# A change to a kernel

A Trainium2 kernel in Tile. Each change is traced through the code before it is run; then its result is given, and at the end why.

## The inputs

From the reference program:

~~~python
D_MODEL = 1024
BATCH = 1
SEQ = 256
DEPTH = 2
N_MIXERS = 2
N_POOL_LAYERS = (DEPTH + 1) // 2
N_DN_LAYERS = DEPTH // 2
RMS_EPS = 1e-6
POOL_WINDOWS = (2, 4, 8, 16)
POOL_GROUPS = len(POOL_WINDOWS)
POOL_GROUP_DIM = D_MODEL // POOL_GROUPS
DN_HEAD_DIM = 128
DN_HEADS = D_MODEL // DN_HEAD_DIM
DN_KEY_DIM = DN_HEADS * DN_HEAD_DIM
DN_CONV = 4
DN_CHUNK = 64
DN_IN_DIM = 4 * DN_KEY_DIM + 2 * DN_HEADS
DENSE_FF = 2816
N_EXPERTS = 8
TOP_K = 2
EXPERT_FF = 3584
DEPTH_2 = 1
MEM_LEN = 256
HD = 64
SB_HEADS = 8
FOX_HEADS = 8
MEM_HEADS = 4
MEM_HD = 128
D_SB = SB_HEADS * HD
D_FOX = FOX_HEADS * HD
D_MEM = MEM_HEADS * MEM_HD
N_BRANCH = 3
D_FF = 4 * D_MODEL
BLOCK_Q = 128
EPS = 1e-6
NEG_INF = -1e30
SPLITS = (D_SB, D_SB, D_SB, D_FOX, D_FOX, D_FOX, FOX_HEADS, D_MEM, N_BRANCH * D_MODEL)
D_IN = sum(SPLITS)
_drawn_inputs = setup_inputs
def setup_inputs(seed=0):
    out = dict(first_inputs(seed))
    for name, value in second_inputs(seed + 1).items():
        if name != "x":
            out[name + "_2"] = value
    return out
def setup_inputs(seed=0):
    import zlib
    import numpy as np
    out = dict(_drawn_inputs(seed))
    spreads = {}
    factors = {'g_mix_norm_2': 5.423,
     'g_mem_norm_2': 8.0,
     'g_fox_q_2': 8.0,
     'g_fox_k_2': 8.0,
     'g_mem_q_2': 8.0,
     'g_mem_k_2': 8.0,
     'g_mlp_norm_2': 9.36}
    for name, (base, spread) in spreads.items():
        noise = np.random.default_rng([zlib.crc32(name.encode()), seed]).standard_normal(out[name].shape)
        drawn = base * np.exp(spread * noise) if base else spread * noise
        out[name] = __import__('jax').numpy.asarray(drawn.astype(out[name].dtype))
    for name, factor in factors.items():
        out[name] = (out[name] * factor).astype(out[name].dtype)
    return out
~~~

## The kernel

This version passes the check below. Parts that the changes do not touch are left out, as marked.

~~~python
import math
from contextlib import ExitStack, contextmanager, nullcontext
import numpy as np
import concourse.bass as bass
import concourse.tile as tile
from concourse import mybir
from concourse._compat import with_exitstack
F32 = mybir.dt.float32
F32R = mybir.dt.float32r
BF16 = mybir.dt.bfloat16
I32 = mybir.dt.int32
AF = mybir.ActivationFunctionType
OP = mybir.AluOpType
AX = mybir.AxisListType
PSUM = bass.MemoryType.PSUM
# ... lines 16 to 84 left out
        u += [tblk(w, OFF_SBQ + b * 128), tblk(w, OFF_SBK + b * 128)]
    u += nat(OFF_SBV)
    for c0 in (OFF_FQ, OFF_FK, OFF_FV, OFF_MQ):
        u += nat(c0)
    u += branch(0, "w_branch_sb_2")
    u += branch(1, "w_branch_fox_2")
    u += branch(2, "w_branch_mem_2")
    u += [nrow("w_out_2", k, 0, D) for k in range(KD)]
    u += ffn_units(16, lambda i: [tblk("w_ff_up_2", (2 * i + r) * 128) for r in range(2)],
                   "w_ff_down_2")
    return u
def unit_cols(u):
    kind = u[1]
    if kind == "t":
        return u[3] * u[4]
    if kind == "n":
        return u[4] * u[5]
    if kind == "g":
        return 512
    return u[5]
def pack_tiles(units, cap, first=()):
    tiles, cur, n = [], [], 0
    for u in units:
        c = unit_cols(u)
        if n + c > (first[len(tiles)] if len(tiles) < len(first) else cap):
            tiles.append((cur, n))
            cur, n = [], 0
        cur.append(u)
        n += c
    tiles.append((cur, n))
    return tiles
def lay_unit(inp, u):
    w = inp[u[0]][0]
    kind = u[1]
    if kind == "t":
        _, _, c0, k, n = u
        return w[:k * 128, c0:c0 + n].reshape(k, 128, n).transpose(1, 0, 2).reshape(128, k * n)
    if kind == "n":
        _, _, r0, c0, n, k = u
        return w[r0 * 128:(r0 + k) * 128, c0:c0 + n].reshape(k, 128, n).transpose(1, 0, 2).reshape(128, k * n)
    if kind == "g":
        return w[u[2]].reshape(2, 128, 256).transpose(1, 0, 2).reshape(128, 512)
    _, _, e, r, c0, n = u
    return w[e, r * 128:(r + 1) * 128, c0:c0 + n]
def lay_stream(inp, units, cap, first=()):
    tiles = pack_tiles(units, cap, first)
    out = np.empty(128 * sum(n for _, n in tiles), np.float32)
    o = 0
    for us, n in tiles:
        blk = out[o:o + 128 * n].reshape(128, n)
        c = 0
        for u in us:
            m = unit_cols(u)
            blk[:, c:c + m] = lay_unit(inp, u)
            c += m
        o += 128 * n
    return out
def const_cols():
    p = np.arange(128)[:, None]
    f = np.arange(128)[None, :]
    parts = {}
    parts["ident"] = (p == f)
    parts["tri"] = (p <= f)
    parts["tris"] = (p < f)
    parts["low"] = (p >= f)
    parts["ones"] = np.ones((128, 128))
    parts["ones2"] = (p // 64 == f // 64)
    parts["negi"] = np.where(p <= f, 0.0, NEG)
    parts["negs"] = np.where(p < f, 0.0, NEG)
    parts["negc"] = np.where(p >= f, 0.0, NEG)
    parts["iota"] = f + 0 * p
    for s in (1, 2, 4, 8, 16, 32, 64):
        parts["lv%d" % s] = ((p // s) == (f // s) + 1) & ((p // (2 * s)) == (f // (2 * s)))
    parts["m1t"] = ((f // 1) == (p // 1) + 1) & ((p // 2) == (f // 2))
    parts["lt8"] = np.broadcast_to((np.arange(8)[None, :] < np.arange(8)[:, None]).reshape(1, 64), (128, 64))
    icnt = np.zeros((128, 8))
    for g, w in enumerate((2, 4, 8, 16)):
        for t in range(2):
            icnt[:, t * 4 + g] = 1.0 / np.minimum(np.arange(t * 128, t * 128 + 128) + 1, w)
    parts["icnt"] = icnt
# ... lines 165 to 172 stand in the diff
    out = np.zeros((128, 4, 2, 256), np.float32)
    for g, w in enumerate((2, 4, 8, 16)):
        cnt = np.minimum(t + 1, w)
        for sc in range(2):
            d = t - (s + sc * 128)
            out[:, g, sc] = ((d >= 0) & (d < w)) * 1.0 - (d == 0) * cnt
    return out.reshape(128, 2048)
def small_cols(inp):
    parts = {}
    parts["conv"] = inp["dn_conv_w"][0].reshape(4, 24, 128).transpose(2, 1, 0).reshape(128, 96)
    parts["ng"] = inp["dn_norm_g"][0].reshape(128, 1)
    fq = inp["g_fox_q_2"][0]
    fk = inp["g_fox_k_2"][0]
    parts["fqg"] = np.concatenate([fq, fq]).reshape(128, 1)
    parts["fkg"] = np.concatenate([fk, fk]).reshape(128, 1)
    parts["mqg"] = inp["g_mem_q_2"][0].reshape(128, 1)
    parts["mkg"] = inp["g_mem_k_2"][0].reshape(128, 1)
    parts["rw"] = inp["moe_router_w"][0].reshape(KD, 128, NE).transpose(1, 0, 2).reshape(128, KD * NE)
    for n, a in (("dtb", "dn_dt_bias"), ("alog", "dn_a_log"), ("rb", "moe_router_b"), ("bf", "b_forget_2")):
        parts[n] = np.broadcast_to(inp[a][0].reshape(1, 8), (128, 8))
    return parts
SMALL_COLS = [("conv", 96), ("ng", 1), ("fqg", 1), ("fkg", 1), ("mqg", 1), ("mkg", 1),
              ("dtb", 8), ("alog", 8), ("rb", 8), ("bf", 8), ("rw", 64)]
def lay_inputs(inputs):
    inp = {k: np.asarray(v) for k, v in inputs.items()}
    rows = np.stack([inp["norm_mix_g"][0], inp["norm_ffn_g"][0], inp["norm_mix_g"][1], inp["norm_ffn_g"][1],
                     inp["final_norm_g"], inp["pool_scale"][0], inp["g_mem_norm_2"][0],
                     inp["g_mix_norm_2"][0], inp["g_mlp_norm_2"][0]])
    sm = small_cols(inp)
    return {
        "x": np.ascontiguousarray(inp["x"][0]),
        "mem": np.ascontiguousarray(inp["mem_2"][0]),
        "rows": np.ascontiguousarray(rows),
        "g0": np.ascontiguousarray(inp["norm_mix_g"][0].reshape(KD, 128).T),
        "small": np.ascontiguousarray(np.concatenate([sm[n] for n, _ in SMALL_COLS], axis=1)),
        "cst": np.concatenate([v for v in const_cols().values()], axis=1),
        "band": band_const(),
        "slots": slot_const(),
        "w_first": lay_stream(inp, plan_first(), RAW_D),
        "w_moe": lay_stream(inp, plan_moe(), RAW_M),
        "w_second": lay_stream(inp, plan_second(), RAW_D),
    }
CH = [(r, c) for r in range(2) for c in range(2)]
def cs(c):
    return slice(c * 128, (c + 1) * 128)
class Stream:
    def __init__(self, kb, units, src, cap, first=()):
        self.kb, self.src, self.cap = kb, src, cap
        self.raw = None
        self.tiles = pack_tiles(units, cap, first)
        self.units = units
        self.where = []
        for i, (us, n) in enumerate(self.tiles):
            c = 0
            for u in us:
                self.where.append((i, c))
                c += unit_cols(u)
        self.offs = [0]
        for _, n in self.tiles:
            self.offs.append(self.offs[-1] + n)
        self.loaded = {}
        self.next_load = 0
        self.i = 0
    def pool(self, i):
        return self.raw[i % len(self.raw)] if isinstance(self.raw, list) else self.raw
    def load(self, pieces=1):
        i = self.next_load
        if i >= len(self.tiles):
            return
        n = self.tiles[i][1]
        r = self.pool(i).tile([128, self.cap], F32, name="raw")
        step = n // pieces
        for c in range(0, n, step):
            ap = bass.AP(tensor=self.src.tensor, offset=self.src.offset + self.offs[i] * 128 + c,
                         ap=[[n, 128], [1, step]])
            self.kb.nc.sync.dma_start(r[:, c:c + step], ap)
        self.loaded[i] = r
        self.next_load += 1
    def plain(self, expect=None):
        u = self.units[self.i]
        assert expect is None or u[0] == expect, (u, expect)
        t, c = self.where[self.i]
        self.i += 1
        while self.next_load <= t:
            self.load()
        return self.loaded[t][:, c:c + unit_cols(u)]
    def nxt(self, expect=None, gain=None):
        nc = self.kb.nc
        n = unit_cols(self.units[self.i])
        raw = self.plain(expect)
        hi = self.kb.wsp.tile([128, 1024], F32R, name="whi")
        lo = self.kb.wsp.tile([128, 1024], F32R, name="wlo")
        with self.kb.held():
            if gain is None:
                nc.scalar.copy(hi[:, :n], raw)
                nc.vector.tensor_tensor(lo[:, :n], raw, hi[:, :n].bitcast(F32), op=OP.subtract)
            else:
                nc.scalar.activation(hi[:, :n], raw, AF.Copy, scale=gain)
                nc.vector.scalar_tensor_tensor(lo[:, :n], raw, gain, hi[:, :n].bitcast(F32),
                                               op0=OP.mult, op1=OP.subtract)
        return hi, lo
class Slab:
    def __init__(self, pool):
        self.t = pool.tile([128, RAW_M], F32, name="raw")
        self.end, self.tags = 0, {}
    def tile(self, shape, dtype, name, tag=None, bufs=1):
        n = int(np.prod(shape[1:]))
        spots = self.tags.setdefault(tag or name, [])
        if len(spots) < bufs:
            spots.append(self.end)
            self.end += n
            assert self.end <= RAW_M
        else:
            spots.append(spots.pop(0))
        a = self.t[:, spots[-1]:spots[-1] + n]
        if dtype != F32:
            a = a.bitcast(dtype)
        if len(shape) == 3:
            a = a.rearrange("p (a b) -> p a b", a=shape[1])
        return a
class KB:
    def __init__(self, ctx, tc, I, out):
        self.ctx, self.tc, self.I, self.out = ctx, tc, I, out
        self.nc = tc.nc
        self.r, self.sts, self.sqs = {}, {}, {}
        self.pins = [None, None, 0]
    def pool(self, name, bufs=1, **kw):
        return self.tc.tile_pool(name=name, bufs=bufs, reuse_waits="tile", **kw)
    def setup(self, wsp):
        nc, I = self.nc, self.I
        enter, pool = self.ctx.enter_context, self.pool
        self.cp = enter(pool("consts"))
        self.hp = enter(pool("hres"))
        self.gp = enter(pool("gp"))
        self.sp = enter(pool("small", 2))
        self.rxs = ExitStack()
        self.rx = self.rxs.enter_context(pool("rx", 4, side="right"))
        self.wsps = ExitStack()
        self.wsp = self.wsps.enter_context(pool("wsp", wsp, side="right"))
        self.h = self.hp.tile([128, 2, D], F32, name="h")
        x = I["x"].rearrange("(c p) d -> p c d", p=128)
        for c in range(2):
            nc.sync.dma_start(self.h[:, c], x[:, c])
        self.g0 = self.cp.tile([128, KD], F32, name="g0")
        nc.sync.dma_start(self.g0, I["g0"])
        cc = const_cols()
        n = sum(v.shape[1] for v in cc.values())
        ct = self.cp.tile([128, n], F32, name="cst")
        nc.sync.dma_start(ct[:, :128], I["cst"][:, :128])
        self.C = {}
        o = 0
        for k, v in cc.items():
            self.C[k] = ct[:, o:o + v.shape[1]]
            o += v.shape[1]
        m = sum(w for _, w in SMALL_COLS)
        st = self.cp.tile([128, m], F32, name="smallc")
        o = 0
# ... lines 330 to 337 stand in the diff
        def rest():
            nc.sync.dma_start(ct[:, 128:], I["cst"][:, 128:])
            nc.sync.dma_start(st, I["small"])
            nc.sync.dma_start(slots, I["slots"])
        self.rest = rest
    def start(self):
        self.st.load(self.st.tiles[0][1] // 1024)
    def row(self, i):
        g = self.gp.tile([128, D], F32, name="grow", bufs=2)
        r = self.I["rows"]
        self.nc.sync.dma_start(g, bass.AP(tensor=r.tensor, offset=r.offset + i * D, ap=[[0, 128], [1, D]]))
        return g
    def mm3(self, out, l, r, first, last):
        mm = self.nc.tensor.matmul
        mm(out, l[0], r[0], start=first, stop=False)
        mm(out, l[0], r[1], start=False, stop=False)
        mm(out, l[1], r[0], start=False, stop=last)
    def split_ps(self, hi, lo, ps):
        self.last_hi = self.nc.scalar.copy(hi, ps)
        self.last_lo = self.nc.vector.tensor_tensor(lo, ps, hi.bitcast(F32), op=OP.subtract)
    def hold(self, act, dve, units):
        self.pins = [act, dve, units]
    def first(self, ins, others):
        for o in others:
            self.tc.add_manual_dep(o.ins, ins.ins.name,
                                   mybir.DependencyInfo(mybir.DependencyClass.NoSync, mybir.DependencyReason.DATA),
                                   reason="order of the chain")
    def soon(self, n):
        return self.tc.high_priority(offset=n) if n else nullcontext()
    @contextmanager
    def held(self):
        if self.pins[2] <= 0:
            yield
            return
        self.pins[2] -= 1
        with self.tc.issue_after(self.pins[0].ins), self.tc.issue_after(self.pins[1].ins):
            yield
    @contextmanager
    def behind(self, last=None):
        hi, lo = last or (self.last_hi, self.last_lo)
        with self.tc.issue_after(hi.ins), self.tc.issue_after(lo.ins):
            yield
    def guess(self, y, x):
        self.nc.vector.tensor_scalar(y.bitcast(I32), x.bitcast(I32), -0.5, float(0x5F3759DF), op0=OP.mult, op1=OP.add)
    def rsqrt(self, x, pool, cols, name="rq"):
        V = self.nc.vector
        t = pool.tile([128, cols], F32, name=name + "t")
        y = pool.tile([128, cols], F32, name=name)
        self.guess(y, x)
        for _ in range(3):
            V.tensor_tensor(t, y, y, op=OP.mult)
            V.scalar_tensor_tensor(t, t, -0.5, x, op0=OP.mult, op1=OP.mult)
            V.scalar_tensor_tensor(y, t, 1.5, y, op0=OP.add, op1=OP.mult)
        return y
    def rsqrt1(self, x, name):
        V, pool = self.nc.vector, self.sp
        m = pool.tile([128, 1], F32, name=name + "m")
        t = pool.tile([128, 1], F32, name=name + "t")
        y = pool.tile([128, 1], F32, name=name)
        self.guess(y, x)
        V.tensor_scalar(m, x, -0.5, None, op0=OP.mult)
        for _ in range(3):
            V.scalar_tensor_tensor(t, y, m, y, op0=OP.mult, op1=OP.mult)
            V.scalar_tensor_tensor(y, t, 1.5, y, op0=OP.add, op1=OP.mult)
        return y
    def sumsq(self, x, c, name="ss"):
        s = self.sp.tile([128, 2], F32, name=name)
        for i in range(2):
            self.sqs[c, i] = self.square(x[:, c, i * 512:(i + 1) * 512], s[:, i:i + 1])
        return s
    def square(self, x, out, pool=None):
        j = pool.tile([128, 512], F32, name="junk2", bufs=2) if pool else self.gp.tile([128, 512], F32, name="junk")
        self.last_sq = self.nc.scalar.activation(j, x, AF.Square, scale=1.0 / 32, accum_out=out)
        return self.last_sq
    def hsum(self, x, c, r=None):
        s = self.sumsq(x, c)
        t = self.sp.tile([128, 1], F32, name="st")
        self.sts[c] = self.nc.vector.scalar_tensor_tensor(t, s[:, 0:1], EPS, s[:, 1:2], op0=OP.add, op1=OP.add)
        (self.r if r is None else r)[c] = self.rsqrt1(t, "r%d" % c)
    def norm_t(self, h, g, pool, ps, dst=None, name="xn", tname="xT", tag="pt", r=None, tpool=None, prio=1000,
# ... lines 418 to 424 left out
        for c in range(2):
            with self.soon(prio):
                for q in range(2):
                    sl = slice(q * 512, (q + 1) * 512)
# ... lines 429 to 454 left out
    def small_n(self, st, xT, name, n, pool, ps, tag="pt"):
# ... lines 456 to 458 left out
        for k in range(KD):
            ks = slice(k * n, (k + 1) * n)
            self.mm3(p[:n], (w[0][:, ks], w[1][:, ks]), (xT[0][:, k], xT[1][:, k]), k == 0, k == KD - 1)
        t = pool.tile([n, NT], F32, name="sm%d" % n)
        nc.scalar.copy(t, p[:n])
# ... lines 464 to 484 left out
    def pool_layer(self, st):
        nc, tc, I = self.nc, self.tc, self.I
        with self.pool("pl", 1) as pl, self.pool("plps", 4, space=PSUM) as ps, \
# ... lines 488 to 504 left out
            nc.scalar.copy(bandr, band)
# ... lines 506 to 508 left out
            for c in range(2):
                for n in range(2):
                    s = slice(n * 512, (n + 1) * 512)
                    nc.scalar.activation(uh[:, c, s], acc[c][n], AF.Copy, scale=self.r[c])
# ... lines 513 to 516 left out
            for b in range(0, KD, 2):
                p = ps.tile([128, 2, NT], F32, name="pt")
                for r in range(2):
                    ch = slice((b + r) * 128, (b + r + 1) * 128)
# ... lines 521 to 545 left out
    def ffn(self, st, row, pairs, up, down, gate=None, last=False, at=-1, extra=None):
        nc, tc = self.nc, self.tc
        with self.pool("ff", 1) as pl, self.pool("ffps", 4, space=PSUM) as ps, \
# ... lines 549 to 588 left out
            for c in range(2):
                for n in range(2):
                    sl = slice(n * 512, (n + 1) * 512)
# ... lines 592 to 603 left out
    def dn_decay(self, st, xT, pl, pm):
        nc, C = self.nc, self.C
        mm = nc.tensor.matmul
# ... lines 607 to 613 left out
        nc.scalar.activation(e, e, AF.Exp, scale=-1.0)
# ... lines 615 to 624 left out
        nc.scalar.copy(gc, p)
# ... lines 626 to 635 left out
    def dn_core(self, st, xT, dec, pl, wk, pa, pm):
        nc, C = self.nc, self.C
        mm = nc.tensor.matmul
# ... lines 639 to 645 left out
        def conv(part, hp, y):
            ps = proj(part, hp)
            for r in range(2):
                blk = part * 8 + 2 * hp + r
                cw = C["conv"][:, blk * 4:blk * 4 + 4]
                nc.scalar.activation(y[:, r], ps[:, r], AF.Copy, scale=cw[:, 3:4])
# ... lines 652 to 656 left out
        def normed(part, hp, y):
# ... lines 658 to 672 left out
            nc.scalar.copy(y, p)
            if part == 1:
                kd = self.rooms[2].tile([128, 2, 128], F32, name="kdec", bufs=4)
                for r in range(2):
                    h = 2 * hp + r
                    nc.scalar.activation(kd[:, r], n[:, 2 * r], AF.Copy, scale=ekd[:, 0, h:h + 1])
# ... lines 679 to 730 left out
    def softplus(self, out, x, pool, shape):
# ... lines 732 to 736 left out
        nc.scalar.activation(e, e, AF.Exp, scale=-1.0)
# ... lines 738 to 745 left out
    def dn_solve(self, hp, qT, kT, wk, pm, beta, dt):
        nc, C = self.nc, self.C
        mm, V = nc.tensor.matmul, nc.vector
# ... lines 749 to 769 left out
        for s, Q in self.lev.items():
# ... lines 771 to 777 left out
            nc.scalar.copy(packed(T), even(p))
# ... lines 779 to 786 left out
            r = slice(0, Q.shape[2])
# ... lines 788 to 791 left out
    def dn_out(self, hp, prep, vT, wk, pm, beta, egc):
        nc, C = self.nc, self.C
        mm, V = nc.tensor.matmul, nc.vector
# ... lines 795 to 802 left out
        nc.scalar.copy(v, p)
# ... lines 804 to 807 left out
        for r in range(2):
            h = 2 * hp + r
            nc.scalar.activation(vn[:, 2 * r], p[:, r], AF.Copy, scale=beta[:, 0, h:h + 1])
# ... lines 811 to 813 left out
        S = vs.tile([128, 2, 128], F32, name="state", bufs=2)
        nc.scalar.copy(S, p[:, :2])
# ... lines 816 to 820 left out
        qs = kq.tile([128, 4, 128], F32, name="qstate", tag="nmat", bufs=2)
        for r in range(2):
            h = 2 * hp + r
            nc.scalar.activation(qs[:, r], p[:, r], AF.Copy, scale=egc[:, 1, h:h + 1])
            nc.scalar.activation(qs[:, 2 + r], p[:, 2 + r], AF.Copy, scale=egc[:, 1, h:h + 1])
        V.tensor_tensor(qs[:, 0:2], v.rearrange("p (r c) d -> p r c d", c=2)[:, :, 1], qs[:, 0:2], op=OP.subtract)
        p = bank()
        for r in range(2):
            mm(p[:, r], W[:, 2 * r + 1], qs[:, r], start=True, stop=True)
        for r in range(2):
            h = 2 * hp + r
            nc.scalar.activation(vn[:, 2 * r + 1], p[:, r], AF.Copy, scale=beta[:, 1, h:h + 1])
# ... lines 833 to 836 left out
        for r in range(2):
            nc.scalar.copy(o[:, 2 * r], p[:, 2 * r])
            V.tensor_tensor(o[:, 2 * r + 1], p[:, 2 * r + 1], qs[:, 2 + r], op=OP.add)
# ... lines 840 to 847 left out
    def route(self, pl, rp, ps):
        nc, tc, C, V = self.nc, self.tc, self.C, self.nc.vector
        st = self.st
        mm = nc.tensor.matmul
# ... lines 852 to 860 left out
        for c in range(2):
            for q in range(2):
                sl = slice(q * 512, (q + 1) * 512)
# ... lines 864 to 869 left out
                copied = nc.scalar.copy(hT[:, 4 * q:4 * q + 4, cs(c)], p)
# ... lines 871 to 880 left out
            nc.scalar.activation(self.hn[:, c], hg[:, c], AF.Copy, scale=self.r[c])
# ... lines 882 to 891 left out
        V.tensor_reduce(rank, gt, axis=AX.X, op=OP.add)
# ... lines 893 to 908 left out
        V.tensor_reduce(m, lg, axis=AX.X, op=OP.max)
# ... lines 910 to 913 left out
    def gate(self):
        V = self.nc.vector
        lg, m = self.weigh
        V.tensor_tensor(lg, lg, self.sel, op=OP.mult)
        V.tensor_reduce(m, lg, axis=AX.X, op=OP.add)
        V.reciprocal(m, m)
        V.tensor_tensor(self.gates, lg, m[:, :, None].to_broadcast([128, 2, NE]), op=OP.mult)
    def mem_norm(self, ps):
        nc = self.nc
        rp = Slab(self.rx)
        mem = rp.tile([128, 2, D], F32, name="mem")
        m = self.I["mem"].rearrange("(c p) d -> p c d", p=128)
        r = {}
        for c in range(2):
            nc.sync.dma_start(mem[:, c], m[:, c])
            self.hsum(mem, c, r=r)
        _, self.mT = self.norm_t(mem, self.row(6), rp, ps, dst=mem, tname="mT", r=r, tpool=Slab(self.rx))
        self.rp = rp
    def memory(self, st, pa, pm):
        nc, C = self.nc, self.C
        acc = [pm.tile([128, 512], F32, name="pn", bufs=2) for _ in range(2)]
        self.heads(self.nat512(st, self.mT, "w_mem_kv_2", acc), 4, C["mkg"], self.mk, self.rp, pa)
        acc = [pm.tile([128, 512], F32, name="pm%d" % i) for i in range(2)]
        for c, p in enumerate(self.nat512(st, self.mT, "w_mem_kv_2", acc)):
            nc.scalar.copy(self.mv[:, c], p)
    def slots(self, oh, es):
        n = es.stop - es.start
        for c in range(2):
            ins = self.nc.vector.tensor_tensor(oh[:, c, :n], self.C["iota"][:, None, :96].to_broadcast([128, n, 96]),
                                               self.pos[:, c, es][:, :, None].to_broadcast([128, n, 96]),
                                               op=OP.is_equal)
        return ins
    def gather(self, pl, rp, ps):
        nc, V = self.nc, self.nc.vector
        self.xg = pl.tile([128, KD, NE, 96], F32, name="xg")
        oh = rp.tile([128, 2, 1, 96], F32, name="oh")
        ins = self.slots(oh, slice(0, 1))
        with self.tc.issue_after(ins.ins):
            self.gate()
        for q in range(2):
            p = ps.tile([128, 4, 96], F32, name="pt")
            for k in range(4):
                ks = slice((4 * q + k) * 128, (4 * q + k + 1) * 128)
                for c in range(2):
                    nc.tensor.matmul(p[:, k], self.hn[:, c, ks], oh[:, c, 0], start=c == 0, stop=c == 1)
            if q:
                V.tensor_copy(self.xg[:, 4:8, 0], p)
            else:
                nc.scalar.copy(self.xg[:, 0:4, 0], p)
        cnt = pl.tile([128, 1], F32, name="cntf")
        cnti = pl.tile([128, 1], I32, name="cnti")
        self.counts = pl.tile([128, NE], I32, name="counts")
        V.tensor_copy(self.counts, self.pos[:, 2])
        V.tensor_reduce(cnt, self.pos[:, 2], axis=AX.X, op=OP.max)
        V.tensor_copy(cnti, cnt)
        self.most = cnti
    def gather_rest(self, wk, pt, groups):
        nc, V = self.nc, self.nc.vector
        for es in groups:
            n = es.stop - es.start
            oh = wk.tile([128, 2, 3, 96], F32, name="oh", bufs=1)
            self.slots(oh, es)
            for k in range(KD):
                p = pt.tile([128, n, 96], F32, name="pt")
                for c in range(2):
                    nc.tensor.matmul(p, self.hn[:, c, k * 128:(k + 1) * 128], oh[:, c, :n],
                                     start=c == 0, stop=c == 1)
                if k % 2:
                    V.tensor_copy(self.xg[:, k, es], p)
                else:
                    nc.scalar.copy(self.xg[:, k, es], p)
                yield
    def spread(self, e, wk, pt):
        nc, C, V = self.nc, self.C, self.nc.vector
        og = wk.tile([128, 2, 256], F32, name="og", bufs=1)
        for c in range(2):
            V.tensor_scalar(og[:, c], C["iotas"], self.pos[:, c, e:e + 1], self.gates[:, c, e:e + 1],
                            op0=OP.is_equal, op1=OP.mult)
        p = pt.tile([128, 2, 2, 128], F32, name="pt")
        for r in range(2):
            for t in range(2):
# ... lines 995 to 1003 stand in the diff
                self.pool("mody", 1, space=PSUM) as pd:
            with self.pool("mow", 2) as wk, self.tc.manual_schedule(engines={mybir.EngineType.PE}):
                self.expert_loop(wk, pg, pt, pd)
            raws.close()
            self.rxs.close()
    def expert_loop(self, wk, pg, pt, pd):
        nc, C, V = self.nc, self.C, self.nc.vector
        mm = nc.tensor.matmul
        st = self.stm
        self.pins[2] = 0
        spreads = {}
        gx = pg.tile([128, 2, 256], F32, name="gx")
        self.dx = pd.tile([128, 512], F32, name="dx")
        dx, tx = self.dx[:, :256], gx[:, 0].rearrange("p (j f) -> p j f", j=2)
        for t in (gx, self.dx):
            V.memset(t, 0.0)
        chunks = [(e, c) for e in range(NE) for c in range(len(FFC))]
        acc = {}
        count = {}
        prev = None
        def main(p, xg, ws, w, ks=range(KD)):
            for k in ks:
                for s in range(2):
                    mm(p[s * 64:(s + 1) * 64, :w], xg[:, k, 0:64], ws[k][:, s * w:(s + 1) * w],
                       start=k == 0, stop=k == KD - 1)
        def extra(r, xg, ws, w, ks=range(KD)):
            for k in ks:
                for q in range(4):
                    mm(gx[q * 32:(q + 1) * 32, r, :w], xg[:, k, 64:96], ws[k][:, q * w:(q + 1) * w],
                       start=k == 0, stop=k == KD - 1, skip_group_check=True)
        def both(r, p, xg, ws, w):
            if e or c == 3:
                main(p, xg, ws, w // 2)
                step()
                return
            n = RAW_M // w
            for k in range(0, KD, n):
                ks = range(k, min(KD, k + n))
                main(p, xg, ws, w // 2, ks)
                with self.tc.If(count[e] > 64):
                    extra(r, xg, ws, w // 4, ks)
                step()
        def extra_down(hTx, ws, c):
            n = len(ws) // 4
            for f, w in enumerate(ws):
                g, j = divmod(f, n)
                for q in range(4):
                    mm(dx[q * 32:(q + 1) * 32], hTx[:, j, g * 32:(g + 1) * 32], w[:, q * 256:(q + 1) * 256],
                       start=c == 0 and f == 0, stop=c == len(FFC) - 1 and f == len(ws) - 1, skip_group_check=True)
        def tokens(e):
            count[e] = nc.values_load(self.counts[0:1, e:e + 1], engines=(mybir.EngineType.PE,), min_val=0, max_val=NT)
        def step():
            next(rest.get(e, iter(())), None)
        def scatter(e):
            first, more = spreads.pop(e)
            y, yx = ys.pop(e)
            for t in range(2):
                ps = [pt.tile([128, 512], F32, name="pt") for _ in range(2)]
                for n in range(2):
# ... lines 1063 to 1069 stand in the diff
                    self.late = [V.tensor_tensor(hs, ps[n], hs, op=OP.add)]
        ys = {}
        tokens(0)
        rest = {i: self.gather_rest(wk, pt, g) for i, g in enumerate(((slice(1, 2), slice(2, 3)), (slice(3, 5),),
                                                                      (slice(5, 8),)))}
        for i in range(len(chunks) + 1):
            cur = None
            if i < len(chunks):
                e, c = chunks[i]
                w = FFC[c]
                xg = self.xg[:, :, e]
                wg = [st.plain("moe_w_gate") for _ in range(KD)]
                p = pg.tile([128, 512], F32, name="pg")
                both(0, p, xg, wg, w)
                hid = wk.tile([128, 512], F32, name="hid")
                nc.scalar.activation(hid[:, :w // 2], p[:, :w // 2], AF.Silu)
                if ys:
                    scatter(e0)
                if c == 2:
                    spreads[e] = self.spread(e, wk, pt)
                wu = [st.plain("moe_w_up") for _ in range(KD)]
                p = pg.tile([128, 512], F32, name="pu")
                both(1, p, xg, wu, w)
                V.tensor_tensor(hid[:, :w // 2], p[:, :w // 2], hid[:, :w // 2], op=OP.mult)
                if e or c == 3:
                    with self.tc.If(count[e] > 64):
                        extra(0, xg, wg, w // 4)
                        extra(1, xg, wu, w // 4)
                if (e, c) == (1, 1):
                    self.rare(pg, pt, pd)
                hidx = wk.tile([128, 256], F32, name="hidx")
                nc.scalar.activation(hidx[:, :w // 4], gx[:, 0, :w // 4], AF.Silu)
                V.tensor_tensor(hidx[:, :w // 4], gx[:, 1, :w // 4], hidx[:, :w // 4], op=OP.mult)
            if prev:
                e0, c0, hT, hTx = prev
                if c0 == 0:
                    acc[e0] = pd.tile([128, 512], F32, name="dacc")
                wd = [st.plain("moe_w_down") for _ in range(FFC[c0] // 128)]
                for f, wf in enumerate(wd):
                    s, j = divmod(f, len(wd) // 2)
                    for n in range(2):
                        mm(acc[e0][n * 64:(n + 1) * 64], hT[:, j, s * 64:(s + 1) * 64], wf[:, n * 512:(n + 1) * 512],
                           start=c0 == 0 and f == 0, stop=c0 == len(FFC) - 1 and f == len(wd) - 1)
                if i < len(chunks):
                    step()
                if c == 2 and e + 1 < NE:
                    tokens(e + 1)
            if i < len(chunks):
                p = pt.tile([128, 4, 128], F32, name="pt")
                for j in range(w // 256):
                    nc.tensor.transpose(p[:, j], hid[:, j * 128:(j + 1) * 128], C["ident"])
                cur_hT = wk.tile([128, 4, 128], F32, name="hT")
                nc.scalar.copy(cur_hT[:, :w // 256], p[:, :w // 256])
                with self.tc.If(count[e] > 64):
                    for j in range(w // 512):
                        nc.tensor.transpose(tx[:, j], hidx[:, j * 128:(j + 1) * 128], C["ident"])
                    if c:
                        extra_down(hTx, wd, c0)
                cur_hTx = wk.tile([128, 2, 128], F32, name="hTx")
                V.tensor_copy(cur_hTx[:, :w // 512], tx[:, :w // 512])
                cur = (e, c, cur_hT, cur_hTx)
            if prev and c0 == len(FFC) - 1:
                with self.tc.If(count[e0] > 64):
                    extra_down(hTx, wd, c0)
                y = wk.tile([128, 512], F32, name="y", bufs=1)
                nc.scalar.copy(y, acc.pop(e0))
                yx = wk.tile([128, 256], F32, name="yx", bufs=1)
                V.tensor_copy(yx, dx)
                ys[e0] = y, yx
            prev = cur
        scatter(NE - 1)
    def block2(self, st):
        nc, V = self.nc, self.nc.vector
        with self.pool("b2", 1) as pl, ExitStack() as first:
            px = first.enter_context(self.pool("b2x", 1))
            with self.pool("b2ps", 3, space=PSUM) as pa, self.pool("b2pm", 1, space=PSUM) as pm:
                xT, finish = self.entry(px, pl, pa)
                lf, nF = self.forget(st, xT, pl, pm)
                q, k, v = self.qkv(pl)
                for b in range(4):
                    p = self.pair_t(st, xT, "w_in_2", pa)
                    nc.scalar.activation(q[:, b], p[:, 0], AF.Copy, scale=0.125)
                    nc.scalar.copy(k[:, b], p[:, 1])
# ... lines 1153 to 1161 left out
    def nat(self, st, xT, pa, t):
        acc = [pa.tile([128, 512], F32, name="pt") for _ in range(2)]
        for c, p in enumerate(self.nat512(st, xT, "w_in_2", acc)):
            self.nc.scalar.copy(t[:, c], p)
        return [t[:, c] for c in range(2)]
    def entry(self, px, pl, ps):
# ... lines 1168 to 1173 left out
        def scale(eng, c, q):
# ... lines 1175 to 1177 left out
        for c in range(2):
            scale(nc.gpsimd, c, 0)
            with self.tc.issue_after(sq.ins) if c else nullcontext():
                square(0, c, 0)
            ins = scale(V, c, 1)
# ... lines 1183 to 1209 left out
    def nat512(self, st, xT, name, acc):
        for k in range(0, KD, 2):
            w = st.nxt(name)
            for c in range(2):
                cs = slice(c * 128, (c + 1) * 128)
# ... lines 1215 to 1219 left out
    def heads(self, ps2, n, gain, out, wk, ps, tag="pt", bufs=None):
        nc, V = self.nc, self.nc.vector
        w = 512 // n
        for c in range(2):
# ... lines 1224 to 1226 left out
            V.tensor_reduce(s, sq.rearrange("p (h d) -> p h d", h=n), axis=AX.X, op=OP.add)
# ... lines 1228 to 1234 left out
            nc.scalar.activation(out[:, :, cs(c)], p, AF.Copy, scale=gain)
    def forget(self, st, xT, pl, pm):
        nc, C, V = self.nc, self.C, self.nc.vector
        mm = nc.tensor.matmul
# ... lines 1239 to 1249 left out
        nc.scalar.copy(nF, p)
        return lf, nF
    def mix(self, st, xT, first, lf, nF, pl, wk, pa, pm):
        nc, C, V = self.nc, self.C, self.nc.vector
# ... lines 1254 to 1304 left out
    def stick(self, hb, q, k, v, o, wk, pm):
        nc, C, V = self.nc, self.C, self.nc.vector
        mm = nc.tensor.matmul
        po = pm.tile([128, NT], F32, name="po")
        for r in range(2):
            ps = slice(r * 64, (r + 1) * 64)
# ... lines 1311 to 1314 left out
            nc.scalar.copy(z, pz)
            e = wk.tile([128, 384], F32, name="sbe", tag="e2")
            nc.scalar.activation(e, z, AF.Abs)
            nc.scalar.activation(e, e, AF.Exp, scale=-1.0)
# ... lines 1319 to 1335 left out
    def fox(self, hb, q, k, v, lf, nF, o, wk, pm):
        nc, C, V = self.nc, self.C, self.nc.vector
        mm = nc.tensor.matmul
        po = pm.tile([128, NT], F32, name="po")
        for r in range(2):
            h = 2 * hb + r
            ps = slice(r * 64, (r + 1) * 64)
# ... lines 1343 to 1351 left out
            nc.scalar.copy(fr[:, 128:256], pf[:, 0:128])
# ... lines 1353 to 1361 left out
            for c, s in enumerate((slice(0, 128), slice(128, 384))):
                V.tensor_reduce(m[:, c:c + 1], z[:, s], axis=AX.X, op=OP.max, negate=True)
                nc.scalar.activation(z[:, s], z[:, s], AF.Exp, bias=m[:, c:c + 1], accum_out=l[:, c:c + 1])
            V.reciprocal(l, l)
            for c, s in enumerate((slice(0, 128), slice(128, 384))):
# ... lines 1367 to 1370 left out
            nc.scalar.copy(pt, pT)
# ... lines 1372 to 1374 left out
    def mematt(self, hh, mq, mk, mv, o, wk, pm):
        nc, C, V = self.nc, self.C, self.nc.vector
        mm = nc.tensor.matmul
# ... lines 1378 to 1383 left out
        V.tensor_reduce(m, pz, axis=AX.X, op=OP.max)
        V.tensor_scalar(m, m, -sc, None, op0=OP.mult)
        z = wk.tile([128, 2, NT], F32, name="mmz", tag="z2")
        for c in range(2):
            nc.scalar.activation(z[:, c], pz[:, c], AF.Exp, bias=m[:, c:c + 1], scale=sc, accum_out=l[:, c:c + 1])
# ... lines 1389 to 1396 left out
        nc.scalar.copy(pt, pT)
# ... lines 1398 to 1412 left out
    def overflow(self, first, room, pg, pt, pd):
        nc, C, V = self.nc, self.C, self.nc.vector
        mm = nc.tensor.matmul
# ... lines 1416 to 1431 left out
        for e in range(NE):
# ... lines 1433 to 1435 left out
            for q in range(2):
# ... lines 1437 to 1441 left out
                nc.scalar.copy(xg[:, q * 512:(q + 1) * 512], p)
# ... lines 1443 to 1447 left out
            nc.scalar.copy(oht, p[:, :257])
            acc = [pd.tile([128, 512], F32, name="dacc"), self.dx]
            f0 = 0
            for fw in FFC:
# ... lines 1452 to 1465 left out
                for s in halves:
# ... lines 1467 to 1470 left out
                    nc.scalar.copy(hT[:, s * 512:(s + 1) * 512], p)
# ... lines 1472 to 1477 left out
            for s in range(2):
                ys = y[:, s * 512:(s + 1) * 512]
                nc.scalar.activation(ys, acc[s], AF.Copy, scale=oht[:, 256:257])
# ... lines 1481 to 1486 left out
def build(ctx, tc, I, out):
# ... lines 1488 to 1494 left out
    with kb.pool("mkv") as mkp:
# ... lines 1496 to 1502 left out
        more = raws.enter_context(kb.pool("rawm", 4, side="right"))
        kb.stm.raw = [kb.rx] * 4 + [more] * 4
# ... lines 1505 to 1532 left out
~~~

## The check

Each version is built for the chip and then run in the instruction-level simulator with its race detector on. The run must end, and the outputs must be finite and agree with the reference within bounds. A version can fail by a data race, a semaphore race, a deadlock, NaN or inf, wrong values, a read of memory that it has not written, or a refusal by the build. The simulator fills memory that was never written with NaN and refuses most reads of bytes that still belong to an earlier tile. Tile gives a tile its slot at its first write; tiles of one tag take their slots in the order in which the code first writes them, while other ready work may be reordered; a deadlock over slots is found when the kernel is built.

## Change 1, to the kernel above

~~~diff
--- before.py
+++ after.py
@@ -165,8 +165,7 @@
     return {k: np.ascontiguousarray(v, dtype=np.float32) for k, v in parts.items()}
 def slot_const():
     f = np.broadcast_to(np.arange(128), (128, 128))
-    quad = np.arange(128)[:, None] // 32 == np.arange(4)
-    return np.concatenate([f % 64, 64 + f % 32, quad], axis=1).astype(np.float32)
+    return np.concatenate([f % 64, 64 + f % 32], axis=1).astype(np.float32)
 def band_const():
     s = np.arange(128)[:, None]
     t = np.arange(256)[None, :]
@@ -330,8 +329,8 @@
         for k, w in SMALL_COLS:
             self.C[k] = st[:, o:o + w]
             o += w
-        slots = self.cp.tile([128, 260], F32, name="slots")
-        self.C["iotas"], self.C["quad"] = slots[:, :256], slots[:, 256:]
+        slots = self.cp.tile([128, 256], F32, name="slots")
+        self.C["iotas"] = slots
         self.st = Stream(self, plan_first(), I["w_first"], RAW_D)
         self.stm = Stream(self, plan_moe(), I["w_moe"], RAW_M)
         self.st2 = Stream(self, plan_second(), I["w_second"], RAW_D)
@@ -995,9 +994,8 @@
                 nc.tensor.transpose(p[:, r, t], og[:, t, r * 128:(r + 1) * 128], C["ident"])
         first = wk.tile([128, 2, 128], F32, name="og1", bufs=1)
         nc.scalar.copy(first, p[:, 0])
-        more = wk.tile([128, 4, 2, 128], F32, name="og2", bufs=1)
-        for n in range(4):
-            nc.scalar.activation(more[:, n], p[:, 1], AF.Copy, scale=C["quad"][:, n:n + 1])
+        more = wk.tile([128, 2, 128], F32, name="og2", bufs=1)
+        nc.scalar.copy(more, p[:, 1])
         return first, more
     def experts(self, raws):
         with self.pool("mogu", 1, space=PSUM) as pg, self.pool("most", 3, space=PSUM) as pt, \
@@ -1063,7 +1061,8 @@
                     mm(ps[n], first[n * 64:(n + 1) * 64, t], y[n * 64:(n + 1) * 64], start=True, stop=True)
                 with self.tc.If(count[e] > 64):
                     for n in range(4):
-                        mm(ps[n // 2][:, (n % 2) * 256:(n % 2 + 1) * 256], more[:, n, t], yx,
+                        qs = slice(n * 32, (n + 1) * 32)
+                        mm(ps[n // 2][:, (n % 2) * 256:(n % 2 + 1) * 256], more[qs, t], yx[qs],
                            start=False, stop=True, skip_group_check=True)
                 for n in range(2):
                     hs = self.h[:, t, n * 512:(n + 1) * 512]
~~~

### Trace

1. The diff, hunk by hunk.
- `slot_const`: drops the four `quad` columns, so the DRAM input `slots` goes from [128, 260] to [128, 256].
- `setup`: the SBUF tile `slots` shrinks to [128, 256], `C["iotas"]` becomes the whole tile, and `C["quad"]` is gone.
- `spread`: `more` (tag `og2`, `bufs=1`) goes from [128, 4, 2, 128] to [128, 2, 128]. Four masked activations become one `nc.scalar.copy(more, p[:, 1])`.
- `scatter`: the four matmuls under `If(count[e] > 64)` now take `more[qs, t]` and `yx[qs]`, with 32 partitions each starting at 0, 32, 64 and 96. The outputs stay in the two `pt` tiles `ps[0]` and `ps[1]`.

2. Constants. Do source and tile still agree? `f % 64` and `64 + f % 32` have 128 columns each, 256 in all, equal to the tile. `rest()` loads it with `nc.sync.dma_start(slots, I["slots"])`. `spread` reads `C["iotas"]` against `og[:, c]` of [128, 256], the same bytes as the old `slots[:, :256]`. The only printed reader of `C["quad"]` is removed by the third hunk. Omitted code such as `overflow` cannot be checked for another reader.

3. The copy in `spread`. `p` is [128, 2, 2, 128] fp32, 2 KiB, one bank. The transposes write `p[:, r, t]` for r, t in 0..1, so `p[:, 1]` is fully written. The copy writes all of `more`: 128 partitions × 256 columns. ScalarE may read PSUM, and its neighbour `nc.scalar.copy(first, p[:, 0])` is on the same engine. The removed activations carried a read of `slots` and of `p`, and the read of `p` remains. `og2` shrinks from 4096 to 1024 bytes per partition. The slot has `bufs=1`: `spread(e)` writes at `c == 2`, and `scatter(e)` reads during the next expert, after `ys[e0]` is set. That order is unchanged, so no new slot cycle arises.

4. The arithmetic. `more[p, t, tok]` is the gate of the token whose position is `64 + p % 32`, repeated in each group of 32 partitions. `extra_down` writes `dx[q * 32:(q + 1) * 32]` from `w[:, q * 256:(q + 1) * 256]`, so quadrant q of `yx` holds output columns q·256 to q·256+255. Before the change, `more[:, n]` was zero outside quadrant n, and a K=128 contraction kept only that quadrant. After it, the K=32 contraction over `qs` sums the same 32 products. The values agree.

5. Accumulation bits. `mm(ps[n], first[n * 64:(n + 1) * 64, t], y[n * 64:(n + 1) * 64], start=True, stop=True)` writes 128 partitions × 512 columns, setting the bits over the whole bank. The four later matmuls have `start=False` and M=128, so they add. The flags and output regions are untouched by the diff.

6. Legality of the new operands. `more[qs, t]` is [32, 128] and `yx[qs]` is [32, 256], both fp32 in SBUF, starting on the same partition. The Trainium skill, "TensorE: Matmul & The Clock Gate", says the tile row follows the start partition of the two operands, at 0, 32, 64 or 96, and lists a measured four-way row packing at K=32. A start at 96 is therefore named as legal. The same page records a fault on the fourth quadrant in its table of streaming buses, which concerns column groups. The builder's own test of a start at 96 is not printed, so a refusal is possible but has no printed line behind it.

7. The four trips by hand, for t = 0 (t = 1 repeats with new tiles).
- n=0: rows 0–31, `ps[0][:, 0:256]`, output partitions 0–127.
- n=1: rows 32–63, `ps[0][:, 256:512]`, output partitions 0–127.
- n=2: rows 64–95, `ps[1][:, 0:256]`.
- n=3: rows 96–127, `ps[1][:, 256:512]`.

Each `ps` tile is [128, 512] fp32, exactly one 2 KiB bank. So n=0 and n=1 are different row tiles writing one bank in all four quadrants, back to back. The same holds for n=2 and n=3.

8. Does anything keep n=0 and n=1 apart? The Trainium skill, "PSUM — Partial Sum Buffer", states that different row tiles may not access one bank at the same time and that software must synchronise them. It records the collision error for such writes from four fp32 columns upward, and here there are 256. Disjoint columns do not help, because the unit is bank × quadrant. Matmuls start and finish in program order, but matmuls on distinct row groups run concurrently, a few nanoseconds apart, so that order does not separate them. Tile gives two TensorE writes into one bank queue order only, and these two write different columns of a single tile. No instruction, wait or manual dependency stands between the loop's matmuls. `skip_group_check=True` concerns accumulation groups and adds no wait. The conflict is real whenever the block runs.

9. Comparison with the passing code. Before the change all four used the full 128 rows, one row group set, so no two overlapped. The preceding pair at rows 0–63 and 64–127 writes `ps[0]` and `ps[1]`, separate banks, which obeys the rule. In `extra`, the four matmuls into one bank differ in output partitions, so they are column tiles, which are allowed. The new loop is the first printed place with two row tiles on one bank.

10. Does the block run? It needs `count[e] > 64`. With 256 tokens and top-2 routing there are 512 assignments over 8 experts, a mean of 64. Every count can stay at or below 64 only if all eight equal 64 exactly. With drawn router weights at least one expert exceeds 64 almost surely, so the block executes for that expert, twice (t = 0 and 1).

11. Remaining places. `yx` is read by quadrant and is fully written by `V.tensor_copy(yx, dx)`, with `dx` zeroed first by `V.memset(t, 0.0)`. The readers `V.tensor_tensor(hs, ps[n], hs, op=OP.add)` follow the `If` block under Tile's semaphores as before. No unwritten read appears. SBUF use falls and PSUM use is constant.

12. Weighing. Values, shapes and slots hold. One fault follows from the printed lines on every run with a count above 64: unsynchronised writes from row tiles 0 and 32 into the bank of `ps[0]`, then from 64 and 96 into `ps[1]`. A build refusal, for the start at 96 or for this pairing, would come earlier but rests on unseen builder behaviour. A pass would need the detector to accept queue order across row tiles. The forecast is a PSUM bank conflict, reported as a data race at the n=1 matmul in `scatter`.

Verdict before the run: it fails with a data race (chance of passing: 17 in 100).

### Result

The version failed with a data race.

~~~text
PsumBankConflict: PSUM bank conflict (core 0): PE WRITE(pt_14416) and the earlier PE WRITE(pt_14416) both use PSUM bank 4, partitions 0-31, and nothing orders them: the earlier instruction is PE instruction #4416 and engine PE is only synchronized with PE instructions through #4397. PSUM collision: two Tensor Engine matmuls from different row tiles (stationary operands at SBUF partitions 0 and 32, tiling mode 32x128) write the same PSUM bank quadrant (partitions 0-127 and 0-127) without ordering. The PE array runs different row tiles of one tiling mode concurrently; on trn2 this is NRT error 1004 (PSUM_COLLISION) at 4 or more fp32 columns per matmul and silently wrong sums at 1-2 columns.
Prior Instruction I-14421 :  PE Matmult wait:S[DVE_49]>=1004 out=[dt.float32@pt_14416_set:[[512, 128], [1, 256]]] in=[dt.float32@yx_14391_set:[[256, 32], [1, 256]], dt.float32@og2_13901_set:[[256, 32], [1, 128]]] start_tensor_calc=False stop_tensor_calc=True tile_size=(32, 128) tile_position=(0, 0) 
Current Instruction I-14422 :  PE Matmult out=[dt.float32@pt_14416_set+256:[[512, 128], [1, 256]]] in=[dt.float32@yx_14391_set+8192:[[256, 32], [1, 256]], dt.float32@og2_13901_set+8192:[[256, 32], [1, 128]]] start_tensor_calc=False stop_tensor_calc=True tile_size=(32, 128) tile_position=(32, 0)  update:S[PE_49]+=2
~~~

## Trying a fix

Steps 7 and 8 found it. I-14421, PE instruction #4416, is trip n=0 at tile_position (0, 0). I-14422 is n=1 at (32, 0), writing from pt_14416+256 without a wait. PE is synchronized only through #4397. The cure must put a semaphore chain between the two halves of each bank.

~~~diff
--- before.py
+++ after.py
@@ -1060,12 +1060,15 @@
                 for n in range(2):
                     mm(ps[n], first[n * 64:(n + 1) * 64, t], y[n * 64:(n + 1) * 64], start=True, stop=True)
-                with self.tc.If(count[e] > 64):
-                    for n in range(4):
-                        qs = slice(n * 32, (n + 1) * 32)
-                        mm(ps[n // 2][:, (n % 2) * 256:(n % 2 + 1) * 256], more[qs, t], yx[qs],
-                           start=False, stop=True, skip_group_check=True)
-                for n in range(2):
-                    hs = self.h[:, t, n * 512:(n + 1) * 512]
-                    self.late = [V.tensor_tensor(hs, ps[n], hs, op=OP.add)]
+                for m in range(2):
+                    ms = slice(m * 256, (m + 1) * 256)
+                    with self.tc.If(count[e] > 64):
+                        for n in range(2):
+                            q = 2 * n + m
+                            qs = slice(q * 32, (q + 1) * 32)
+                            mm(ps[n][:, ms], more[qs, t], yx[qs],
+                               start=False, stop=True, skip_group_check=True)
+                    for n in range(2):
+                        hs = self.h[:, t, n * 512 + m * 256:n * 512 + (m + 1) * 256]
+                        self.late = [V.tensor_tensor(hs, ps[n][:, ms], hs, op=OP.add)]
         ys = {}
         tokens(0)
~~~

Each If now writes one row tile per bank. The VectorE adds wait for rows 0 and 64, and Tile's same-bank ordering makes rows 32 and 96 wait for those adds, though their columns differ. Tile memory and bank counts stay unchanged. The new risks are a second If per token block, four smaller adds, and dependence on bank-wide tracking across the conditional blocks. The arithmetic is unchanged, so a pass is likely. Chance of passing: 77 in 100.

The patched version passed the check.

The run confirms that the halves of each bank are now ordered and that the values agree; it was not run on a chip. The patch cures the fault and keeps the change whole. It gives up back-to-back trips: the second half waits for VectorE reads. "The cure must put a semaphore chain" is too strong: the kernel before the change had one full-height row tile and needed none between its four trips.

## Why change 1 failed

The rule comes from the message, and the Trainium skill, "PSUM — Partial Sum Buffer", agrees: different row tiles of one tiling mode may not write one bank × quadrant unordered. At 256 columns a chip would raise error 1004. Before the change, full 128-row operands masked by `quad` put the four matmuls of the loop on one full-height row tile, and that protected them.

The trace in hindsight. Step 8 decided it, on the trips of step 7.

The failing run settles two doubts. The build accepted the start at partition 96 (step 6), and the `If(count[e] > 64)` block ran (step 10, a probability argument). The second pair, rows 64 and 96 into `ps[1]`, is not reported because the run stopped at the first; the patched version separates that pair in the same way.

The patched version keeps the smaller `slots` and `og2`, the copy and the 32-row operands, and it ran to the end with values in bounds. That bears out the absence of another reader of `C["quad"]` (step 2, which rested on left-out lines) and the value claims of steps 4, 5 and 11.

To carry over. When a masked full-height matmul is replaced by operands sliced to 32 or 64 partitions, list the operand start partition and the PSUM bank of each matmul. Two different starts of one tiling mode writing one bank × quadrant with no wait or explicit drain between them collide, even on disjoint columns.
